# A change to a kernel

A Trainium2 kernel in raw Bass. Each change is traced through the code before it is run; then its result is given, and at the end why.

## The inputs

From the reference program:

~~~python
D_MODEL = 1024
BATCH = 1
SEQ = 1024
DEPTH = 1
HEAD_DIM = 64
N_HEADS = 8
N_KV_HEADS = 2
GQA_GROUP = N_HEADS // N_KV_HEADS
ATTN_WIDTH = N_HEADS * HEAD_DIM
KV_WIDTH = N_KV_HEADS * HEAD_DIM
POOL_WIDTH = D_MODEL // 2
POOL_WINDOWS = (2, 4, 8, 16)
N_POOL_GROUPS = len(POOL_WINDOWS)
POOL_GROUP_DIM = POOL_WIDTH // N_POOL_GROUPS
MAX_POOL_WINDOW = max(POOL_WINDOWS)
IN_WIDTH = ATTN_WIDTH + 2 * KV_WIDTH + POOL_WIDTH
MIX_WIDTH = ATTN_WIDTH + POOL_WIDTH
WINDOW = 128
BLOCK = 128
ROT_DIM = HEAD_DIM // 4
ROPE_THETA = 500000.0
D_FF = 4 * D_MODEL
N_MOD = 6
EPS = 1e-6
MAX_START = 1024
kernel_name = "hybrid_swa_sink_pool_adaln_block"
_drawn_inputs = setup_inputs
def setup_inputs(seed: int = 0) -> dict:
    key = jax.random.key(seed)
    ks = jax.random.split(key, 20)
    f32 = jnp.float32
    nrm = lambda k, shape, s: jax.random.normal(k, shape, f32) * s
    x = nrm(ks[0], (BATCH, SEQ, D_MODEL), 1.0)
    c = nrm(ks[1], (BATCH, D_MODEL), 1.0)
    start = jax.random.randint(ks[2], (BATCH, 1), 0, MAX_START, dtype=jnp.int32)
    positions = (start + jnp.arange(SEQ, dtype=jnp.int32)[None, :]).astype(jnp.int32)
    return {
        "x": x,
        "c": c,
        "positions": positions,
        "w_ada": nrm(ks[3], (DEPTH, D_MODEL, N_MOD * D_MODEL), 0.5 * D_MODEL ** -0.5),
        "b_ada": nrm(ks[4], (DEPTH, N_MOD * D_MODEL), 0.01),
        "norm1_g": 1.0 + nrm(ks[5], (DEPTH, D_MODEL), 0.05),
        "w_in": nrm(ks[6], (DEPTH, D_MODEL, IN_WIDTH), D_MODEL ** -0.5),
        "q_norm_g": 1.0 + nrm(ks[7], (DEPTH, HEAD_DIM), 0.05),
        "k_norm_g": 1.0 + nrm(ks[8], (DEPTH, HEAD_DIM), 0.05),
        "attn_sinks": nrm(ks[9], (DEPTH, N_HEADS), 0.5),
        "pool_w": nrm(ks[10], (DEPTH, N_POOL_GROUPS, POOL_GROUP_DIM, POOL_GROUP_DIM), POOL_GROUP_DIM ** -0.5),
        "pool_scale": 1.0 + nrm(ks[11], (DEPTH, POOL_WIDTH), 0.1),
        "w_o": nrm(ks[12], (DEPTH, MIX_WIDTH, D_MODEL), MIX_WIDTH ** -0.5),
        "norm2_g": 1.0 + nrm(ks[13], (DEPTH, D_MODEL), 0.05),
        "w_mlp_in": nrm(ks[14], (DEPTH, D_MODEL, D_FF), D_MODEL ** -0.5),
        "w_mlp_out": nrm(ks[15], (DEPTH, D_FF, D_MODEL), D_FF ** -0.5),
    }
def setup_inputs(seed=0):
    import zlib
    import numpy as np
    out = dict(_drawn_inputs(seed))
    spreads = {}
    factors = {'b_ada': 3.505,
     'norm1_g': 5.162,
     'q_norm_g': 8.0,
     'k_norm_g': 8.0,
     'attn_sinks': 200.0,
     'pool_scale': 2.726,
     'norm2_g': 7.256}
    for name, (base, spread) in spreads.items():
        noise = np.random.default_rng([zlib.crc32(name.encode()), seed]).standard_normal(out[name].shape)
        drawn = base * np.exp(spread * noise) if base else spread * noise
        out[name] = __import__('jax').numpy.asarray(drawn.astype(out[name].dtype))
    for name, factor in factors.items():
        out[name] = (out[name] * factor).astype(out[name].dtype)
    return out
~~~

## The kernel

This version passes the check below. Parts that the changes do not touch are left out, as marked.

~~~python
from contextlib import ExitStack
import concourse.bass as bass
import numpy as np
from concourse import mybir
P = 128
F32 = mybir.dt.float32
F32R = mybir.dt.float32r
BF16 = mybir.dt.bfloat16
I32 = mybir.dt.int32
ALU = mybir.AluOpType
ACT = mybir.ActivationFunctionType
AX_X = mybir.AxisListType.X
HEAD_DIM = 64
# ... lines 14 to 22 left out
SH1, SC1, G1, SH2, SC2, G2 = range(6)
# ... lines 24 to 33 left out
def build(nc, x, c, positions, w_ada, b_ada, norm1_g, w_in, q_norm_g, k_norm_g, attn_sinks,
          pool_w, pool_scale, w_o, norm2_g, w_mlp_in, w_mlp_out, out):
    S, D = x.shape[1], x.shape[2]
    IN = w_in.shape[2]
    FF = w_mlp_in.shape[2]
    NH = attn_sinks.shape[1]
    PW = pool_scale.shape[1]
    AW = NH * HEAD_DIM
    KVW = (IN - AW - PW) // 2
# ... lines 43 to 46 left out
    KD = D // P
    NBLK = FF // FB
    NK = KD // 2
# ... lines 50 to 52 left out
    QKV = AW + 2 * KVW
# ... lines 54 to 57 left out
    wada = w_ada[0].rearrange("(p k) n -> p k n", k=KD)
# ... lines 59 to 62 left out
    with ExitStack() as ctx:
        def sem(name):
            return ctx.enter_context(nc.semaphore(name))
        def sb(name, shape, dt=F32):
            return ctx.enter_context(nc.sbuf_tensor(name, shape, dt))
        KB = 1024
        def over(name, shape, at, dt=F32):
            with ExitStack() as hold:
                if at:
                    hold.enter_context(nc.sbuf_tensor(name + "_below", [P, at // 4], F32))
                return hold.enter_context(nc.sbuf_tensor(name, shape, dt))
        ident = sb("ident", [P, P])
        ones = sb("ones", [P, P])
        small = sb("small", [P, 256])
        cols = sb("cols", [P, 72])
        a1, b1, a2, b2 = (small[:, 8 * j:8 * j + 8] for j in range(4))
        silu = small[:, 32:40]
# ... lines 80 to 96 left out
        AT_SLOTS, AT_RAW, AT_ACC, AT_R, AT_H, AT_TOP = 0, 32 * KB, 48 * KB, 52 * KB, 132 * KB, 196 * KB
        slots = over("slots", [P, NT, D], AT_SLOTS)
        raw = over("raw", [P, RING, 1024], AT_RAW)
        acc = over("acc", [P, D], AT_ACC)
        with ExitStack() as mix_ctx:
            mix_ctx.enter_context(nc.sbuf_tensor("below_mix", [P, AT_R // 4], F32))
            def mb(name, shape, dt=F32):
                return mix_ctx.enter_context(nc.sbuf_tensor(name, shape, dt))
# ... lines 105 to 117 left out
            usb = mb("u_rows", [P, 2, PW])
# ... lines 119 to 142 left out
        TL = over("t_sums_lo", [P, 3, NK, HS], AT_SLOTS, F32R)
        TH = over("t_sums_hi", [P, 3, NK, HS], AT_R + 36 * KB, F32R)
# ... lines 145 to 160 left out
        act_scr = nc.dram_tensor("act_scratch", [7, NBLK, P, HS], F32, kind="Internal").ap()
        x2_scr = nc.dram_tensor("x2_scratch", [NT, P, D], F32, kind="Internal").ap()
        psum = ctx.enter_context(nc.psum_tensor("psum", [P, 8, 512], F32))
        windows = psum[:, 1:3, 0:2 * BAND].rearrange("p b (g s) -> p b g s", s=BAND)
        def bank(j):
# ... lines 166 to 175 stand in the diff
            stream += [(job, k) for k in range(KD)]
        stream += [("wo", k) for k in range(KD)]
        stream += [("x", k) for k in range(KD)]
        stream += [("w1", 0), ("w1", 1), ("w1", 2), ("w1", 3)]
        place = {piece: n for n, piece in enumerate(stream)}
        assert EARLY % WIDE == RING and (len(stream) - EARLY) % RING == 0
# ... lines 182 to 187 stand in the diff
        def buffer_of(n):
            if n < EARLY:
# ... lines 190 to 196 left out
        c_in, rows_in, params_in = sem("c_in"), sem("rows_in"), sem("params_in")
        x_in = [sem("x_in0"), sem("x_in1")]
        ident_made = sem("ident_made")
        rows_turned = sem("rows_turned")
        cols_ready = sem("cols_ready")
# ... lines 202 to 206 left out
        posf_ready = sem("posf_ready")
        mask_ready = sem("mask_ready")
        mod_summed = sem("mod_summed")
# ... lines 210 to 216 stand in the diff
        wqkv_hi, wqkv_lo = sem("wqkv_hi"), sem("wqkv_lo")
        wo_hi = sem("wo_hi")
# ... lines 219 to 221 left out
        h_half, h_hi, h_lo = [sem("h_half0"), sem("h_half1")], sem("h_hi"), sem("h_lo")
        u_done, u_kept = sem("u_done"), sem("u_kept")
        band_done, pooled_kept, pout_done, pout_kept = sem("band_done"), sem("pooled_kept"), sem("pout_done"), sem("pout_kept")
        carry_added, carry_kept = sem("carry_added"), sem("carry_kept")
        q_done, kv_done = sem("q_done"), sem("kv_done")
# ... lines 227 to 257 left out
        block = ctx.enter_context(nc.Block())
        def hT(t):
# ... lines 260 to 265 stand in the diff
            return bank(7) if kv == 0 and i < NT - 2 else bank(0)
        def p_blocks(i, kv, blk=None):
# ... lines 268 to 273 left out
        HEAD = 2
# ... lines 275 to 279 left out
        HEAD_QUAD = {"C11": "A11", "C21": "A12", "C12": "S1", "C22": "A22"}
# ... lines 281 to 284 left out
        DOWN = ("P1", "P6", "P2", "P7", "P5", "P4", "P3")
# ... lines 286 to 334 left out
        def raw2_landed(eng, n):
            loads = sum(1 + len(W2_LOADS[step_name(m)]) for m in range(n % RAWS2, n + 1, RAWS2))
            eng.wait_ge(raw2_in[n % RAWS2], 16 * loads)
        def w2_summed_by(eng, n):
            if step_name(n) in ("P6", "P5", "P4", "P3"):
                eng.wait_ge(w2_summed, sum(step_name(m) in ("P6", "P5", "P4", "P3") for m in range(n + 1)))
        POOL_STEPS = (0, 2, 4)
        def op2_made(eng, n):
            if n in POOL_STEPS:
                eng.wait_ge(op2_lo_pool, POOL_STEPS.index(n) + 1)
            else:
                eng.wait_ge(op2_lo_dve, n + 1 - sum(m < n for m in POOL_STEPS))
        class Chain:
            def __init__(self, eng, s, base=0):
                self.eng, self.s, self.n, self.base = eng, s, 0, base
            def step(self, ins):
                ins.then_inc(self.s, 1)
                self.n += 1
            def wait(self):
                self.eng.wait_ge(self.s, self.base + self.n)
        def x2_part(i):
            return 0 if i < 4 else 1 if i < 7 else 2
        def landed(eng, piece):
            n = place[piece]
            buf, use, _ = buffer_of(n)
            eng.wait_ge(raw_in[buf], 16 * use)
            return piece_at(n)
        def wo_lo_made(eng, k):
            if k in WO_DVE:
                eng.wait_ge(wo_lo_dve, WO_DVE.index(k) + 1)
            else:
                eng.wait_ge(wo_lo_pool, WO_POOL.index(k) + 1)
        def freed(eng, n):
            before = buffer_of(n)[2]
            if before < 0:
# ... lines 370 to 376 stand in the diff
                eng.wait_ge(x2_ready, k + 1)
            elif kind == "wo":
                wo_lo_made(eng, k)
            else:
                eng.wait_ge({"wu": wu_lo, "wqkv": wqkv_lo}[kind], k + 1)
        def source(kind, k):
            if kind == "wu":
                return win[:, 2 * k:2 * k + 2, QKV:IN]
            if kind == "wqkv":
                return win[:, k, 0:QKV]
            if kind == "wo":
                return wo[:, k, :]
            if kind == "x":
                return x_rows[k * P:(k + 1) * P, :]
# ... lines 391 to 399 stand in the diff
            if kind == "w1":
                return a.rearrange("p (k n) -> p k n", k=4)
            return a
        rows = pr[:, 0, :, :].rearrange("p h n -> p (h n)")[:, 0:P]
        posi = pr[:, 1, :, :].rearrange("p h n -> p (h n)")[:, 0:P].bitcast(I32)
        scale_row = pr[:, 1, :, :].rearrange("p h n -> p (h n)")[:, 512:1024]
        cin = small[:, 192:200]
        acc_sc = squares[:, :]
# ... lines 408 to 410 left out
        def _(sp):
            def load(n):
                kind, k = stream[n]
                freed(sp, n)
# ... lines 415 to 427 stand in the diff
            sp.dma_start(scale_row, pool_scale.to_broadcast([P, PW])).then_inc(params_in, 16)
            sp.dma_start(poolw[:, :, :], pool_w[0].rearrange("g c d -> c g d")).then_inc(params_in, 16)
# ... lines 430 to 440 left out
            for n in range(place[("wo", 0)], len(stream)):
                kind, k = stream[n]
                if (kind, k) == ("wo", 4):
                    sp.wait_ge(kv_done, NT)
                    sp.dma_start(g1b[:, :], b_ada[:, G1 * D:G1 * D + D].to_broadcast([P, D])).then_inc(g1_in, 16)
# ... lines 446 to 459 left out
            def load_g2(k):
# ... lines 461 to 464 left out
                if k == KD:
                    sp.dma_start(g2in[:, :], b_ada[:, G2 * D:G2 * D + D].to_broadcast([P, D])).then_inc(g2_in, 16)
                else:
                    sp.dma_start(g2in[:, :], source("g2", k)).then_inc(g2_in, 16)
            def store_head(b, quad):
                c_ = {q: c for c, q in HEAD_QUAD.items()}
# ... lines 471 to 557 left out
            for j in range(4):
                sp.wait_ge(y_mixed, Y_COUNT["Y12", j])
                sp.dma_start(out_rows[j * P:(j + 1) * P, HS:D], yU[:, j, :]).then_inc(out_quad[2], 16)
# ... lines 561 to 564 left out
        def _(act):
            act.wait_ge(c_in, 16)
            nc.scalar.activation(ctmp, cin, ACT.Exp, scale=-1.0).then_inc(exp_c, 1)
            act.dma_start(rows[0:48, :], b_ada[0].rearrange("(j p) -> j p", p=P)).then_inc(rows_in, 16)
            act.dma_start(rows[48:56, :], norm1_g[0].rearrange("(j p) -> j p", p=P)).then_inc(rows_in, 16)
            act.dma_start(rows[56:64, :], norm2_g[0].rearrange("(j p) -> j p", p=P)).then_inc(rows_in, 16)
            act.dma_start(posi[64:72, :], positions[0].rearrange("(j p) -> j p", p=P)).then_inc(rows_in, 16)
            def square_x(t):
                act.wait_ge(x_in[t % 2], 16 * (t // 2 + 1))
                if t >= 1:
                    act.wait_ge(x_squared, t)
                if t >= 4:
                    act.wait_ge(qk_sums, t - 1)
                nc.scalar.activation(junk if t < 4 else junk_late, xh[:, t % 2, :], ACT.Square,
                                     accum_out=ssx[:, t:t + 1]).then_inc(x_squared, 1)
            def scale_x(t):
# ... lines 581 to 594 stand in the diff
                elif t == 2:
                    act.wait_ge(kv_done, 1)
                act.wait_ge(h_half[h], t + 1)
                nc.scalar.copy(hT(t)[0][:, 4 * h:4 * h + 4, :], xh[:, t % 2, 512 * h:512 * h + 512]
                               .rearrange("p (k n) -> p k n", n=P)).then_inc(h_hi, 1)
            def hi_wu(j):
                a = landed(act, ("wu", j))
                nc.scalar.copy(wih[:, 2 * j:2 * j + 2, QKV:IN], a.rearrange("p (k n) -> p k n", k=2)).then_inc(wu_hi, 1)
            def hi_wqkv(k):
                a = landed(act, ("wqkv", k))
                nc.scalar.copy(wih[:, k, 0:QKV], a[:, 0:QKV]).then_inc(wqkv_hi, 1)
            square_x(0)
            square_x(1)
# ... lines 608 to 627 stand in the diff
                    act.wait_ge(pv_done, 2 * i + kv - 1)
                for blk in range(1 if i == 0 else 2):
                    nc.scalar.copy(pTh[:, kv, blk, :, :].rearrange("p h q -> p (h q)"), bank(4 + blk)).then_inc(pT_hi, 1)
# ... lines 631 to 652 left out
            def hi_qk(i):
# ... lines 654 to 660 left out
                nc.scalar.copy(kT[:, :, 0, i % 2, :],
                               psum[:, 2, 0:NKV * P].rearrange("p (g n) -> p g n", g=NKV)).then_inc(qk_hi, 1)
            def keep_pout(i):
                act.wait_ge(pout_done, i + 1)
                nc.scalar.copy(slots[:, i, D - PW:D], bank(7)).then_inc(pout_kept, 1)
            def hi_wo(k):
                a = landed(act, ("wo", k))
                nc.scalar.copy(woh[:, k, :], a).then_inc(wo_hi, 1)
            def hi_mix(i, h):
# ... lines 670 to 675 left out
                nc.scalar.copy(mTh[:, 4 * h:4 * h + 4, :],
                               slots[:, i, 512 * h:512 * h + 512].rearrange("p (k n) -> p k n", n=P)).then_inc(mix_hi, 1)
            def keep_u(t):
# ... lines 679 to 685 stand in the diff
                    act.wait_ge(qk_sums, t)
                nc.scalar.activation(squares[:, 0:AW], bank(6), ACT.Square).then_inc(q_squared, 1)
            def square_kv(t):
                act.wait_ge(kv_done, t + 1)
                if t >= 1:
                    act.wait_ge(qk_sums, t)
                nc.scalar.activation(squares[:, AW:AW + KVW], psum[:, 3, 0:KVW], ACT.Square).then_inc(kv_squared, 1)
            def hi_v(t):
                if t >= 4:
                    act.wait_ge(pv_done, 2 * (t - 2))
                nc.scalar.copy(vv[:, t % 4, :, 0, :],
                               psum[:, 3, KVW:2 * KVW].rearrange("p (g d) -> p g d", g=NKV)).then_inc(v_hi, 1)
            def keep_pooled(t):
                act.wait_ge(band_done, t + 1)
                if t < 2:
                    act.wait_ge(x_squared, t + 3)
                nc.scalar.copy(pooledT[:, :].rearrange("p (b g s) -> p b g s", b=2, s=P),
                               windows[:, :, :, 0:P]).then_inc(pooled_kept, 1)
            def sines():
                act.wait_ge(angles_ready, 1)
                for j, at in ((1, 0), (2, 0), (0, ANG), (3, ANG)):
# ... lines 707 to 720 stand in the diff
            keep_pout(0)
            square_x(3)
# ... lines 723 to 725 left out
            scale_x(3)
            keep_u(2)
# ... lines 728 to 940 left out
            for b in range(HEAD, NBLK):
                last = b + 1 == NBLK
# ... lines 943 to 968 left out
        def _(dve):
            own_d = Chain(dve, own["dve"])
            v = nc.vector
            v.memset(ones[:, :], 1.0).then_inc(ident_made, 1)
            dve.wait_ge(exp_c, 1)
            own_d.step(v.tensor_scalar(ctmp, ctmp, 1.0, None, ALU.add))
            own_d.wait()
            own_d.step(v.reciprocal(ctmp, ctmp))
            own_d.wait()
            own_d.step(v.tensor_tensor(silu, cin, ctmp, ALU.mult))
            own_d.wait()
            def add_piece(target_acc, piece, k, done):
                a = landed(dve, piece)
                if k == 0:
                    v.tensor_scalar(target_acc, a, silu[:, 0:1], None, ALU.mult).then_inc(done, 1)
                else:
                    v.scalar_tensor_tensor(out=target_acc, in0=a, scalar=silu[:, k:k + 1], in1=target_acc,
                                           op0=ALU.mult, op1=ALU.add).then_inc(done, 1)
            def angles():
                a0, a1_, a2_ = (ang[:, j * ANG:(j + 1) * ANG] for j in range(3))
                a3 = ang[:, 3 * ANG:4 * ANG]
                inv = (np.float32(ROPE_THETA) ** (-np.arange(0, ROT_DIM, 2, dtype=np.float32) / np.float32(ROT_DIM)))
                for f in range(HALF):
                    ins = v.tensor_scalar(a0.rearrange("p (t f) -> p t f", f=HALF)[:, :, f], cols[:, 64:72],
                                          float(inv[f]), None, ALU.mult)
                own_d.step(ins)
                own_d.wait()
                own_d.step(v.tensor_scalar(a1_, a0, float(1 / (2 * np.pi)), ROUND_MAGIC, ALU.mult, ALU.add))
                own_d.wait()
                own_d.step(v.tensor_scalar(a2_, a1_, -ROUND_MAGIC, None, ALU.add))
                own_d.wait()
                for part in (TWO_PI_1, TWO_PI_2, TWO_PI_3):
                    own_d.step(v.scalar_tensor_tensor(out=a0, in0=a2_, scalar=-part, in1=a0, op0=ALU.mult, op1=ALU.add))
                    own_d.wait()
                own_d.step(v.tensor_scalar(a0, a0, PI_LIMIT, -PI_LIMIT, ALU.min, ALU.max))
                own_d.wait()
                own_d.step(v.tensor_scalar(a3, a0, -1.0, None, ALU.mult))
                own_d.wait()
# ... lines 1007 to 1050 stand in the diff
                    ins = v.tensor_scalar(xh[:, t % 2, k * P:(k + 1) * P], xT_banks(t)[:, k * P:(k + 1) * P],
# ... lines 1052 to 1058 stand in the diff
            def lo_wu(j):
                a = landed(dve, ("wu", j))
                dve.wait_ge(wu_hi, j + 1)
                v.tensor_tensor(wil[:, 2 * j:2 * j + 2, QKV:IN], a.rearrange("p (k n) -> p k n", k=2),
                                wih[:, 2 * j:2 * j + 2, QKV:IN].bitcast(F32), ALU.subtract).then_inc(wu_lo, 1)
            def lo_wqkv(k):
# ... lines 1065 to 1086 stand in the diff
                    dve.wait_ge(pT_hi, p_blocks(i, kv, blk))
                    v.tensor_tensor(pTl[:, kv, blk, :, :].rearrange("p h q -> p (h q)"), bank(4 + blk),
                                    pTh[:, kv, blk, :, :].rearrange("p h q -> p (h q)").bitcast(F32),
                                    ALU.subtract).then_inc(pT_lo, 1)
            def maxes(i, kv):
# ... lines 1092 to 1104 left out
                own_d.wait()
                own_d.step(v.scalar_tensor_tensor(out=mr[:, g], in0=mx[:, g], scalar=-1.0, in1=rq(i)[:, g],
                                                  op0=ALU.mult, op1=ALU.mult))
                own_d.wait()
                own_d.step(v.tensor_tensor(negm[:, g], mr[:, g], nsink[:, g], ALU.min))
                own_d.wait()
                v.tensor_tensor(earg[:, g], sink[:, g], negm[:, g], ALU.add).then_inc(max_ready, 1)
            def dens(i, kv):
# ... lines 1113 to 1115 left out
                own_d.wait()
# ... lines 1117 to 1137 left out
            def add_carry(t):
                dve.wait_ge(pooled_kept, t + 1)
                c4 = carry[:, :, :].rearrange("p (b g) s -> p b g s", b=2)
                if t >= 1:
                    head = pooledT[:, :].rearrange("p (b g s) -> p b g s", b=2, s=P)[:, :, :, 0:MAX_WINDOW]
                    dve.wait_ge(carry_kept, t)
                    v.tensor_tensor(head, head, c4, ALU.add).then_inc(carry_added, 1)
                    dve.wait_ge(carry_added, t)
                v.tensor_copy(c4, windows[:, :, :, P:BAND]).then_inc(carry_kept, 1)
            def add_job_pieces(pieces):
                for n in pieces:
# ... lines 1149 to 1155 stand in the diff
            def sum_qk(t):
                dve.wait_ge(q_squared, t + 1)
                dve.wait_ge(kv_squared, t + 1)
                v.tensor_reduce(ssq, squares[:, 0:AW + KVW]
                                .rearrange("p (h d) -> p h d", d=HEAD_DIM), AX_X, ALU.add).then_inc(qk_sums, 1)
            def gain_q(t):
# ... lines 1162 to 1164 left out
                v.tensor_tensor(qkn[:, 0:NH, :], bank(6).rearrange("p (h d) -> p h d", d=HEAD_DIM),
                                bcast(gqk[:, 0, :], 1, NH), ALU.mult).then_inc(q_gained, 1)
            def norm_k(t):
# ... lines 1168 to 1175 left out
                v.tensor_tensor(vv[:, t % 4, :, 1, :],
                                psum[:, 3, KVW:2 * KVW].rearrange("p (g d) -> p g d", g=NKV),
                                vv[:, t % 4, :, 0, :].bitcast(F32), ALU.subtract).then_inc(v_lo, 1)
            dve.wait_ge(params_in, 16 * 5)
            own_d.step(v.tensor_scalar(nsink, sink, -1.0, None, ALU.mult))
            v.tensor_tensor(poolw[:, :, :].rearrange("p g d -> p (g d)"),
                            poolw[:, :, :].rearrange("p g d -> p (g d)"), scale_row, ALU.mult).then_inc(poolw_ready, 1)
            own_d.step(v.tensor_scalar(gqk[:, 0, :], gqk[:, 0, :], SCALE, None, ALU.mult))
# ... lines 1184 to 1190 stand in the diff
            add_carry(0)
            lo_h(2, 0)
            lo_h(2, 1)
# ... lines 1194 to 1199 left out
            for t in range(2, NT):
                maxes(t - 2, 0)
# ... lines 1202 to 1210 stand in the diff
                        own_d.step(v.scalar_tensor_tensor(out=a2, in0=a2, scalar=1.0, in1=cols[:, 56:64],
                                                          op0=ALU.add, op1=ALU.mult))
                        own_d.wait()
# ... lines 1214 to 1250 left out
            def make_x2(i):
                dve.wait_ge(wo_used, 2 * i + 2)
                v.tensor_tensor(slots[:, i, :], banks(1 if i % 2 else 6), g1b[:, :], ALU.mult).then_inc(x2_gated, 1)
                a = landed(dve, ("x", i))
                dve.wait_ge(x2_gated, i + 1)
# ... lines 1256 to 1262 stand in the diff
                if k == 0:
                    v.tensor_scalar(acc[:, :], g2in[:, :], silu[:, 0:1], None, ALU.mult).then_inc(job_summed, 1)
                else:
# ... lines 1266 to 1272 stand in the diff
            maxes(NT - 2, 0)
            lo_wo(2)
# ... lines 1275 to 1278 left out
            lo_wo(4)
            lo_qk(NT - 1)
# ... lines 1281 to 1291 stand in the diff
            lo_mix(2, 0)
            maxes(NT - 1, 0)
# ... lines 1294 to 1307 left out
            def sum_pair(j):
# ... lines 1309 to 1314 left out
                at = slice(j * P, (j + 1) * P)
                b12, b22 = h2F[:, NK + j, 1, 0:NK, :], h2F[:, NK + j, 1, NK:KD, :]
                own_d.step(v.tensor_tensor(TF[:, 0, :, at], b12, f32(h2T[:, j, 0, 0:NK, :]), ALU.subtract))
                own_d.wait()
                v.tensor_tensor(TF[:, 0, :, at], TF[:, 0, :, at], f32(h2T[:, j, 1, 0:NK, :]), ALU.subtract).then_inc(t_made, 1)
                dve.wait_ge(t_made, 2 * j + 1)
                v.tensor_tensor(TF[:, 1, :, at], b22, TF[:, 0, :, at], ALU.subtract).then_inc(t_made, 1)
            def by_tile(a):
                return a.rearrange("p k (i s) -> p i k s", s=P)
            def sum_fourth():
# ... lines 1325 to 1329 left out
                own_d.wait()
# ... lines 1331 to 1467 left out
            def gather(n, j):
                name, first = DOWN[n], 4 * (n % 2)
# ... lines 1470 to 1686 left out
        def _(pe):
            mm = nc.tensor.matmul
            def tr(o, i, rows_=P):
                return nc.tensor.transpose(o, i, ident[0:rows_, 0:rows_])
            def three(o, wh, wl, ah, al, first, last, adds=False):
                mm(o, wh, ah, start=first, stop=False, skip_group_check=adds)
                mm(o, wh, al, start=False, stop=False, skip_group_check=adds)
                return mm(o, wl, ah, start=False, stop=last, skip_group_check=adds)
            def turn_x(t):
                pe.wait_ge(x_scaled, t + 1)
# ... lines 1697 to 1719 stand in the diff
                if kv:
                    pe.wait_ge(pT_lo, p_blocks(i, 0))
# ... lines 1722 to 1740 left out
            def score(i, kv):
# ... lines 1742 to 1745 left out
                else:
                    pe.wait_ge(h_half[1], 3)
# ... lines 1748 to 1757 left out
            def project_u(t):
                if t >= 1:
                    pe.wait_ge(u_kept, t)
                if t >= 3:
                    pe.wait_ge(attn_kept, 2 * (t - 2))
                project(bank(0), QKV, IN, t, u=True).then_inc(u_done, 1)
# ... lines 1764 to 1785 left out
            def pool_windows(t):
                pe.wait_ge(u_kept, t + 1)
# ... lines 1788 to 1791 left out
                elif t + 1 < NT:
                    pe.wait_ge(h_half[0], t + 2)
                    pe.wait_ge(h_half[1], t + 2)
                else:
                    pe.wait_ge(qk_lo, t)
                for j in range(NP):
                    ins = mm(windows[:, j // 2, j % 2, :], usb[:, t % 2, j * P:(j + 1) * P], band[:, j, :],
                             start=True, stop=True)
                ins.then_inc(band_done, 1)
            pe.wait_ge(ident_made, 2)
# ... lines 1802 to 1825 stand in the diff
            pool_out(0)
            pe.wait_ge(v_lo, 1)
            project(psum[:, 3, 0:2 * KVW], AW, QKV, 1).then_inc(kv_done, 1)
            turn_qk(0)
            project_u(2)
# ... lines 1831 to 1833 left out
            for t in range(2, NT):
                if t >= 3:
                    project_u(t)
                if t in (3, 5):
                    pe.wait_ge(job_summed, 8 * (t // 2))
                    pe.wait_ge(carry_kept, t)
# ... lines 1840 to 1846 stand in the diff
                else:
                    turn_qk(t - 1)
                pe.wait_ge(q_gained, t)
                project(bank(6), 0, AW, t).then_inc(q_done, 1)
                if t == 2:
                    for h in range(2):
                        pe.wait_ge(h_half[h], 4)
# ... lines 1854 to 1859 left out
                project(psum[:, 3, 0:2 * KVW], AW, QKV, t).then_inc(kv_done, 1)
# ... lines 1861 to 1864 left out
                pe.wait_ge(u_kept, t + 1)
# ... lines 1866 to 1869 left out
            def project_out(i, k):
                pair = 1 if i % 2 else 6
                if k == 0:
# ... lines 1873 to 1879 stand in the diff
                if i == 0:
# ... lines 1881 to 1883 left out
                for n in range(2):
                    ins = three(bank(pair + n), mTh[:, k, :], mTl[:, k, :], woh[:, k, 512 * n:512 * n + 512],
# ... lines 1886 to 1909 left out
            def gate_rows(pair):
                for n in range(2):
                    ins = mm(bank(pair + n), ones[:, :], acc[:, 512 * n:512 * n + 512], start=True, stop=True)
                ins.then_inc(mod_turned, 1)
# ... lines 1914 to 1962 left out
            def up_product(b, name):
# ... lines 1964 to 1972 left out
                elif b < HEAD + 2:
                    pe.wait_ge(head_relu, max(n + 1 for n, out_ in enumerate(HEAD_OUT) if HEAD_BANK[out_] == o))
                elif name == "P1":
                    pe.wait_ge(c11_relu, kept_count(b - 2))
                else:
                    pe.wait_ge(up_mixed, mix_count(b - 2, {"P6": "U3", "P5": "C12", "P4": "C21"}[name]))
# ... lines 1979 to 1985 stand in the diff
                        x = {"P5": 0, "P6": 1, "P4": 2}[name]
                        h, l, to = TH[:, x, k, :], TL[:, x, k, :], bank(o)
                    else:
                        i, kk = {"P1": (0, k), "P2": (0, NK + k), "P3": (NK, NK + k), "P7": (NK, k)}[name]
                        h, l = h2T[:, i:i + 4, 0, kk, :], h2T[:, i:i + 4, 1, kk, :]
                        to = bank(o).rearrange("p (i s) -> p i s", s=P)
# ... lines 1992 to 2003 left out
            for b in range(2):
                for c_ in ("C11", "C21"):
# ... lines 2006 to 2009 left out
                    head_half(b, c_, "A" + c_[1] + "2", early, NK, False, True).then_inc(head_done, 1)
# ... lines 2011 to 2026 left out
            for b in range(HEAD, NBLK):
                for name in UP_NEXT:
                    up_product(b, name)
                    n = b - HEAD - KD - 1
                    if n in (0, 1) and name == "P6":
                        at = 3 if b % 2 else 7
# ... lines 2033 to 2035 left out
            def down_tile(n, j):
                name, p, f = step_name(n), n // NBLK, n % NBLK
                first = 4 * (p % 2)
# ... lines 2039 to 2052 left out
                cut = slice(j * P, (j + 1) * P)
# ... lines 2054 to 2077 left out
~~~

## The check

Each version is built for the chip and then run in the instruction-level simulator with its race detector on. The run must end, and the outputs must be finite and agree with the reference within bounds. A version can fail by a data race, a semaphore race, a deadlock, NaN or inf, wrong values, a read of memory that it has not written, or a refusal by the build. The simulator fills memory that was never written with NaN and refuses most reads of bytes that still belong to an earlier tile.

## Change 1, to the kernel above

~~~diff
--- before.py
+++ after.py
@@ -166,10 +166,12 @@
             return psum[:, j, :]
         def banks(j):
             return psum[:, j:j + 2, :].rearrange("p b n -> p (b n)")
-        stream = [("sh1", k) for k in range(KD)]
-        stream += [("sc1", k) for k in range(KD)]
-        stream += [("wu", k) for k in range(KD // 2)]
-        stream += [("wqkv", k) for k in range(KD)]
+        stream = []
+        for h in range(2):
+            stream += [("sh1", 4 * h + j) for j in range(4)]
+            stream += [("sc1", 4 * h + j) for j in range(4)]
+            stream += [("wu", 2 * h + j) for j in range(2)]
+            stream += [("wqkv", 4 * h + j) for j in range(4)]
         EARLY = len(stream)
         WIDE = RING + NT
         for job in ("sh2", "sc2", "g1"):
@@ -182,6 +184,7 @@
         EARLY_USE = EARLY // WIDE + 1
         MLP_USE = EARLY_USE + (len(stream) - 4 - EARLY) // RING
         WO_POOL, WO_DVE = (0, 5, 6), (1, 2, 3, 4, 7)
+        SC1_DVE = 6
         JOB_LOADS = (4, 4, 4, 3, 4, 4, 1, 0)
         adaln_jobs = ("sh2", "sc2", "g1", "g2")
         mod_of = {"sh1": SH1, "sc1": SC1, "g1": G1, "sh2": SH2, "sc2": SC2, "g2": G2}
@@ -210,7 +213,8 @@
         job_summed = sem("job_summed")
         g1_in = sem("g1_in")
         mod_turned = sem("mod_turned")
-        sc1_turned = sem("sc1_turned")
+        cols_summed = sem("cols_summed")
+        sc1_used = sem("sc1_used")
         mod_taken = sem("mod_taken")
         a1_ready = sem("a1_ready")
         wu_hi, wu_lo = sem("wu_hi"), sem("wu_lo")
@@ -260,6 +264,10 @@
             return (hT1[:, 0, :, :], hT1[:, 1, :, :]) if t == 1 else (hTh, hTl)
         def rq(t):
             return rqs[:, NHD_ROOTS * (t % 3):NHD_ROOTS * (t % 3) + NHD_ROOTS]
+        def h_count(t, h):
+            return (2 * h + t if t < 2 else 2 * t + h) + 1
+        def u_bank(t):
+            return bank(4 if t == 1 else 0)
         def xT_banks(t):
             return banks({0: 6, 1: 4, 2: 4}.get(t, 1))
         def attn_bank(i, kv):
@@ -370,7 +378,10 @@
                 return
             kind, k = stream[before]
             if kind in ("sh1", "sc1"):
-                eng.wait_ge(mod_summed, k + 1 + (KD if kind == "sc1" else 0) + (kind == "sc1" and k == KD - 1))
+                if kind == "sc1" and k >= SC1_DVE:
+                    eng.wait_ge(sc1_used, k - SC1_DVE + 1)
+                else:
+                    eng.wait_ge(mod_summed, 16 * (k // 4) + 8 * (kind == "sc1") + 2 * (k % 4) + 2)
             elif kind in adaln_jobs:
                 eng.wait_ge(job_summed, KD * adaln_jobs.index(kind) + k + 1)
             elif kind == "x":
@@ -391,9 +402,12 @@
             if kind == "w1":
                 return w1[:, NK * (k % 2):NK * (k % 2) + NK, FB * (k // 2):FB * (k // 2) + FB]
             m = mod_of[kind]
+            if kind in ("sh1", "sc1"):
+                at = m * D + 512 * (k // 4)
+                return wada[:, 2 * (k % 4):2 * (k % 4) + 2, at:at + 512]
             return wada[:, k, m * D:(m + 1) * D]
         def target(kind, a):
-            if kind == "wu":
+            if kind in ("wu", "sh1", "sc1"):
                 return a.rearrange("p (k n) -> p k n", k=2)
             if kind == "wqkv":
                 return a[:, 0:QKV]
@@ -415,13 +429,13 @@
                 sp.dma_start(target(kind, piece_at(n)), source(kind, k)).then_inc(raw_in[buffer_of(n)[0]], 16)
             def load_x(t):
                 if t >= 2:
-                    sp.wait_ge(h_lo, 2 * (t - 1))
+                    sp.wait_ge(h_lo, h_count(t - 2, 1))
                 sp.dma_start(xh[:, t % 2, :], x_rows[t * P:(t + 1) * P, :]).then_inc(x_in[t % 2], 16)
             sp.dma_start(cin, c[0].rearrange("(p k) -> p k", k=KD)).then_inc(c_in, 16)
             first_job = place[("sh2", 0)]
             for n in range(first_job):
                 load(n)
-                if n == 7:
+                if n == 3:
                     load_x(0)
                     load_x(1)
             load_x(2)
@@ -581,14 +595,14 @@
                 act.wait_ge(x_root, max(t, 1))
                 nc.scalar.activation(xh[:, t % 2, :], xh[:, t % 2, :], ACT.Copy,
                                      scale=rx[:, t:t + 1]).then_inc(x_scaled, 1)
-            def make_h_half(t):
-                if t == 0:
-                    act.wait_ge(a1_ready, 2)
+            def make_h_one(h):
+                t = 1
+                act.wait_ge(a1_ready, h + 1)
                 act.wait_ge(x_turned, t + 1)
-                for k in range(NK, KD):
+                for k in range(4 * h, 4 * h + 4):
                     ins = nc.scalar.activation(xh[:, t % 2, k * P:(k + 1) * P], xT_banks(t)[:, k * P:(k + 1) * P],
                                                ACT.Identity, bias=b1[:, k:k + 1], scale=a1[:, k:k + 1])
-                ins.then_inc(h_half[1], 1)
+                ins.then_inc(h_half[h], 1)
             def hi_h(t, h):
                 if t >= 3:
                     act.wait_ge(kv_done, t)
@@ -608,20 +622,20 @@
             scale_x(0)
             scale_x(1)
             hi_wu(0)
+            hi_h(0, 0)
             hi_wu(1)
-            hi_h(0, 0)
-            make_h_half(0)
-            hi_h(0, 1)
+            make_h_one(0)
+            hi_h(1, 0)
+            for k in range(4):
+                hi_wqkv(k)
             hi_wu(2)
             hi_wu(3)
-            for k in range(5):
+            hi_h(0, 1)
+            make_h_one(1)
+            hi_wqkv(4)
+            hi_h(1, 1)
+            for k in range(5, KD):
                 hi_wqkv(k)
-            make_h_half(1)
-            hi_wqkv(5)
-            hi_h(1, 0)
-            hi_wqkv(6)
-            hi_wqkv(7)
-            hi_h(1, 1)
             def hi_pT(i, kv):
                 act.wait_ge(p_turned, 2 * i + kv + 1)
                 if i >= 1:
@@ -679,7 +693,7 @@
                 act.wait_ge(u_done, t + 1)
                 if t >= 2:
                     act.wait_ge(band_done, t - 1)
-                nc.scalar.copy(usb[:, t % 2, :], bank(0)).then_inc(u_kept, 1)
+                nc.scalar.copy(usb[:, t % 2, :], u_bank(t)).then_inc(u_kept, 1)
             def square_q(t):
                 act.wait_ge(q_done, t + 1)
                 if t >= 1:
@@ -707,14 +721,14 @@
                     nc.scalar.activation(trig[:, :, j, :], ang[:, at:at + ANG].rearrange("p (t f) -> p t f", f=HALF),
                                          ACT.Sin).then_inc(trig_ready, 1)
             keep_u(0)
-            square_x(2)
             square_q(0)
             square_kv(0)
             hi_v(0)
+            square_x(2)
+            keep_u(1)
+            scale_x(2)
+            keep_pooled(0)
             sines()
-            scale_x(2)
-            keep_u(1)
-            keep_pooled(0)
             hi_h(2, 0)
             hi_h(2, 1)
             square_q(1)
@@ -1007,44 +1021,37 @@
                 own_d.step(v.tensor_tensor(a3, a3, a0, ALU.max))
                 own_d.wait()
                 v.tensor_scalar(a1_, a3, -1.0, float(np.pi / 2), ALU.mult, ALU.add).then_inc(angles_ready, 1)
-            for n in range(2 * KD):
-                if n >= 1:
-                    dve.wait_ge(mod_summed, n)
-                if n < KD:
-                    add_piece(acc[:, :], ("sh1", n), n, mod_summed)
-                elif n < 2 * KD - 1:
-                    add_piece(acc_sc, ("sc1", n - KD), n - KD, mod_summed)
-                else:
-                    a = landed(dve, ("sc1", KD - 1))
-                    for h in range(2):
-                        cut = slice(512 * h, 512 * h + 512)
-                        v.scalar_tensor_tensor(out=acc_sc[:, cut], in0=a[:, cut], scalar=silu[:, KD - 1:KD],
-                                               in1=acc_sc[:, cut], op0=ALU.mult, op1=ALU.add).then_inc(mod_summed, 1)
-                if n == 4:
-                    dve.wait_ge(rows_in, 16 * 4)
-                    v.tensor_copy(rows[64:72, :], posi[64:72, :]).then_inc(posf_ready, 1)
-                if n == KD + 2:
-                    dve.wait_ge(rows_turned, 1)
-                    v.tensor_copy(cols[:, :], psum[:, 4, 0:72]).then_inc(cols_ready, 1)
-                if n == 2 * KD - 4:
-                    dve.wait_ge(cols_ready, 1)
-                    dve.wait_ge(mod_turned, 1)
-                    v.tensor_reduce(b1, banks(0).rearrange("p (k n) -> p k n", n=P), AX_X, ALU.add).then_inc(mod_taken, 1)
-                    dve.wait_ge(mod_taken, 1)
-                    own_d.step(v.tensor_tensor(b1, b1, cols[:, 8 * SH1:8 * SH1 + 8], ALU.add))
+            summed = 0
+            def add_half(kind, k):
+                nonlocal summed
+                h, a = k // 4, landed(dve, (kind, k))
+                to = (acc if kind == "sh1" else acc_sc)[:, 512 * h:512 * h + 512]
+                for j in range(2):
+                    c_ = 2 * (k % 4) + j
+                    if summed >= 1:
+                        dve.wait_ge(mod_summed, summed)
+                    if c_ == 0:
+                        v.tensor_scalar(to, a[:, 0:512], silu[:, 0:1], None, ALU.mult).then_inc(mod_summed, 1)
+                    else:
+                        v.scalar_tensor_tensor(out=to, in0=a[:, 512 * j:512 * j + 512], scalar=silu[:, c_:c_ + 1],
+                                               in1=to, op0=ALU.mult, op1=ALU.add).then_inc(mod_summed, 1)
+                    summed += 1
+            def shift_1(h):
+                c4 = slice(4 * h, 4 * h + 4)
+                dve.wait_ge(cols_summed, 2 * h + 1)
+                own_d.step(v.tensor_tensor(b1[:, c4], psum[:, 1, 4 * h:4 * h + 4],
+                                           cols[:, 8 * SH1 + 4 * h:8 * SH1 + 4 * h + 4], ALU.add))
             def scale_1(h):
                 c4 = slice(4 * h, 4 * h + 4)
-                dve.wait_ge(sc1_turned, h + 1)
-                own_d.step(v.tensor_reduce(a1[:, c4], bank(2 + h).rearrange("p (k n) -> p k n", n=P), AX_X, ALU.add))
-                own_d.wait()
-                own_d.step(v.tensor_tensor(a1[:, c4], a1[:, c4],
+                dve.wait_ge(cols_summed, 2 * h + 2)
+                own_d.step(v.tensor_tensor(a1[:, c4], psum[:, 2, 4 * h:4 * h + 4],
                                            cols[:, 8 * SC1 + 4 * h:8 * SC1 + 4 * h + 4], ALU.add))
                 own_d.wait()
                 v.scalar_tensor_tensor(out=a1[:, c4], in0=a1[:, c4], scalar=1.0, in1=cols[:, 48 + 4 * h:52 + 4 * h],
                                        op0=ALU.add, op1=ALU.mult).then_inc(a1_ready, 1)
             def make_h(t, h):
                 if t == 0:
-                    dve.wait_ge(a1_ready, 1)
+                    dve.wait_ge(a1_ready, h + 1)
                 if h == 0:
                     dve.wait_ge(x_turned, t + 1)
                 for k in range(4 * h, 4 * h + 4):
@@ -1052,7 +1059,7 @@
                                           a1[:, k:k + 1], b1[:, k:k + 1], ALU.mult, ALU.add)
                 ins.then_inc(h_half[h], 1)
             def lo_h(t, h):
-                dve.wait_ge(h_hi, 2 * t + h + 1)
+                dve.wait_ge(h_hi, h_count(t, h))
                 v.tensor_tensor(hT(t)[1][:, 4 * h:4 * h + 4, :],
                                 xh[:, t % 2, 512 * h:512 * h + 512].rearrange("p (k n) -> p k n", n=P),
                                 hT(t)[0][:, 4 * h:4 * h + 4, :].bitcast(F32), ALU.subtract).then_inc(h_lo, 1)
@@ -1065,22 +1072,45 @@
                 a = landed(dve, ("wqkv", k))
                 dve.wait_ge(wqkv_hi, k + 1)
                 v.tensor_tensor(wil[:, k, 0:QKV], a[:, 0:QKV], wih[:, k, 0:QKV].bitcast(F32), ALU.subtract).then_inc(wqkv_lo, 1)
+            add_half("sh1", 0)
+            add_half("sh1", 1)
+            dve.wait_ge(rows_in, 16 * 4)
+            v.tensor_copy(rows[64:72, :], posi[64:72, :]).then_inc(posf_ready, 1)
+            add_half("sh1", 2)
+            add_half("sh1", 3)
+            dve.wait_ge(rows_turned, 1)
+            v.tensor_copy(cols[:, :], psum[:, 4, 0:72]).then_inc(cols_ready, 1)
+            dve.wait_ge(cols_ready, 1)
+            angles()
+            for k in range(4):
+                add_half("sc1", k)
+            shift_1(0)
             scale_1(0)
             make_h(0, 0)
-            scale_1(1)
             lo_wu(0)
             lo_h(0, 0)
             lo_wu(1)
+            add_half("sh1", 4)
+            lo_h(1, 0)
+            lo_wqkv(0)
+            lo_wqkv(1)
+            add_half("sh1", 5)
+            lo_wqkv(2)
+            lo_wqkv(3)
+            add_half("sh1", 6)
+            add_half("sh1", 7)
+            for k in range(4, SC1_DVE):
+                add_half("sc1", k)
+            shift_1(1)
+            scale_1(1)
+            make_h(0, 1)
+            lo_wu(2)
             lo_h(0, 1)
-            lo_wu(2)
             lo_wu(3)
-            for k in range(4):
+            lo_wqkv(4)
+            lo_h(1, 1)
+            for k in range(5, KD):
                 lo_wqkv(k)
-            make_h(1, 0)
-            for k in range(4, KD):
-                lo_wqkv(k)
-            lo_h(1, 0)
-            lo_h(1, 1)
             def lo_pT(i, kv):
                 nb = 1 if i == 0 else 2
                 for blk in range(nb):
@@ -1149,7 +1179,7 @@
                     if n >= 1:
                         dve.wait_ge(job_summed, n)
                     if n in (8, 16):
-                        dve.wait_ge(mod_turned, n // 8 + 1)
+                        dve.wait_ge(mod_turned, n // 8)
                     add_piece(acc[:, :], (adaln_jobs[n // 8], n % 8), n % 8, job_summed)
             early_pieces = ([], [], range(4, 6), [], range(11, 13), range(15, 16), range(18, 20), range(22, 24))
             late_pieces = (range(0, 4), [], range(6, 8), range(8, 11), range(13, 15), range(16, 18), range(20, 22), [])
@@ -1184,7 +1214,6 @@
             own_d.wait()
             gain_q(0)
             sum_qk(0)
-            angles()
             norm_k(0)
             make_h(2, 0)
             make_h(2, 1)
@@ -1202,9 +1231,9 @@
                 add_job_pieces(early_pieces[t])
                 if t in (3, 5):
                     dst, m = (b2, SH2) if t == 3 else (a2, SC2)
-                    dve.wait_ge(mod_turned, t // 2 + 1)
+                    dve.wait_ge(mod_turned, t // 2)
                     v.tensor_reduce(dst, banks(1).rearrange("p (k n) -> p k n", n=P), AX_X, ALU.add).then_inc(mod_taken, 1)
-                    dve.wait_ge(mod_taken, t // 2 + 1)
+                    dve.wait_ge(mod_taken, t // 2)
                     own_d.step(v.tensor_tensor(dst, dst, cols[:, 8 * m:8 * m + 8], ALU.add))
                     own_d.wait()
                     if t == 5:
@@ -1256,7 +1285,7 @@
                 v.tensor_tensor(slots[:, i, :], slots[:, i, :], a, ALU.add).then_inc(x2_ready, 1)
             def add_g2(k):
                 if k == 0:
-                    dve.wait_ge(mod_turned, 4)
+                    dve.wait_ge(mod_turned, 3)
                 else:
                     dve.wait_ge(job_summed, 24 + k)
                 dve.wait_ge(g2_in, 16 * (k + 1))
@@ -1266,7 +1295,7 @@
                     v.scalar_tensor_tensor(out=acc[:, :], in0=g2in[:, :], scalar=silu[:, k:k + 1], in1=acc[:, :],
                                            op0=ALU.mult, op1=ALU.add).then_inc(job_summed, 1)
             def keep_g2(n, at):
-                dve.wait_ge(mod_turned, 5 + n)
+                dve.wait_ge(mod_turned, 4 + n)
                 dve.wait_ge(g2_in, 16 * (KD + 1))
                 v.tensor_tensor(g2b[:, HS * n:HS * n + HS], bank(at), g2in[:, HS * n:HS * n + HS],
                                 ALU.add).then_inc(mod_taken, 1)
@@ -1281,11 +1310,11 @@
             dens(NT - 2, 1)
             lo_pT(NT - 2, 0)
             lo_wo(7)
-            dve.wait_ge(mod_turned, 4)
+            dve.wait_ge(mod_turned, 3)
             dve.wait_ge(g1_in, 16)
             v.tensor_tensor(g1b[:, :], banks(1), g1b[:, :], ALU.add).then_inc(mod_taken, 1)
             lo_mix(1, 0)
-            dve.wait_ge(mod_taken, 4)
+            dve.wait_ge(mod_taken, 3)
             make_x2(0)
             lo_mix(1, 1)
             lo_pT(NT - 2, 1)
@@ -1697,23 +1726,27 @@
                 for k in range(KD):
                     ins = tr(xT_banks(t)[:, k * P:(k + 1) * P], xh[:, t % 2, k * P:(k + 1) * P])
                 ins.then_inc(x_turned, 1)
-            def keep_clock(n, at):
+            def keep_clock(n, at, c_=0):
                 for _ in range(n):
-                    mm(psum[:, at, 0:P], ident[:, :], ident[:, :], start=True, stop=True)
+                    mm(psum[:, at, c_:c_ + P], ident[:, :], ident[:, :], start=True, stop=True)
             def turn_sums(o, sums):
                 for k in range(o.shape[1] // P):
                     ins = tr(o[:, k * P:(k + 1) * P], sums[:, k * P:(k + 1) * P])
                 return ins
-            def project(o, a, b, t, u=False):
-                for k in range(KD):
+            def project_half(o, a, b, t, half, u=False):
+                for k in range(4 * half, 4 * half + 4):
                     if u and k % 4 == 0:
-                        pe.wait_ge(h_lo, 2 * t + k // 4 + 1)
+                        pe.wait_ge(h_lo, h_count(t, half))
                     if t == 0 and u:
                         pe.wait_ge(wu_lo, k // 2 + 1)
                     if t == 0 and not u:
                         pe.wait_ge(wqkv_lo, k + 1)
                     h, l = hT(t)
                     ins = three(o, h[:, k, :], l[:, k, :], wih[:, k, a:b], wil[:, k, a:b], k == 0, k == KD - 1)
+                return ins
+            def project(o, a, b, t, u=False):
+                for h in range(2):
+                    ins = project_half(o, a, b, t, h, u)
                 return ins
             def turn_p(i, kv):
                 pe.wait_ge(normed, 2 * i + kv + 1)
@@ -1802,24 +1835,48 @@
             pe.wait_ge(rows_in, 16 * 4)
             pe.wait_ge(posf_ready, 1)
             tr(psum[:, 4, 0:72], rows[0:72, :], 72).then_inc(rows_turned, 1)
-            pe.wait_ge(mod_summed, KD)
-            turn_sums(banks(0), acc).then_inc(mod_turned, 1)
-            pe.wait_ge(mod_summed, 2 * KD - 5)
+            def column_sum(at, n, a, by, first, last):
+                return mm(psum[:, at, n:n + 1], a, by, start=first, stop=last, skip_group_check=True)
+            def sum_columns(at, sums, h):
+                for n in range(4 * h, 4 * h + 4):
+                    ins = column_sum(at, n, sums[:, n * P:(n + 1) * P], ones[:, 0:1], True, True)
+                ins.then_inc(cols_summed, 1)
+            pe.wait_ge(mod_summed, 8)
+            sum_columns(1, acc, 0)
             keep_clock(8, 2)
             turn_x(0)
             pe.wait_ge(cols_ready, 1)
             turn_x(1)
-            keep_clock(6, 2)
-            for h in range(2):
-                pe.wait_ge(mod_summed, 2 * KD + h)
-                turn_sums(bank(2 + h), acc_sc[:, 512 * h:512 * h + 512]).then_inc(sc1_turned, 1)
-            pe.wait_ge(mod_taken, 1)
+            pe.wait_ge(mod_summed, 12)
+            keep_clock(8, 2)
+            pe.wait_ge(mod_summed, 16)
+            sum_columns(2, acc_sc, 0)
             keep_clock(14, 0)
-            project_u(0)
-            project(bank(6), 0, AW, 0).then_inc(q_done, 1)
-            project(psum[:, 3, 0:2 * KVW], AW, QKV, 0).then_inc(kv_done, 1)
-            project_u(1)
+            project_half(bank(0), QKV, IN, 0, 0, u=True)
+            project_half(u_bank(1), QKV, IN, 1, 0, u=True)
+            project_half(bank(6), 0, AW, 0, 0)
+            project_half(psum[:, 3, 0:2 * KVW], AW, QKV, 0, 0)
+            pe.wait_ge(mod_summed, 24)
+            sum_columns(1, acc, 1)
+            for k in range(SC1_DVE, KD):
+                a = landed(pe, ("sc1", k))
+                for j in range(2):
+                    c_ = 2 * (k % 4) + j
+                    for n in range(4):
+                        ins = column_sum(2, 4 + n, a[:, 512 * j + n * P:512 * j + (n + 1) * P], silu[:, c_:c_ + 1],
+                                         c_ == 2 * (SC1_DVE % 4) and n == 0, False)
+                ins.then_inc(sc1_used, 1)
+            pe.wait_ge(mod_summed, 28)
+            for n in range(4, 8):
+                ins = column_sum(2, n, acc_sc[:, n * P:(n + 1) * P], ones[:, 0:1], False, True)
+            ins.then_inc(cols_summed, 1)
+            keep_clock(14, 1, P)
+            project_half(bank(0), QKV, IN, 0, 1, u=True).then_inc(u_done, 1)
+            project_half(bank(6), 0, AW, 0, 1).then_inc(q_done, 1)
+            project_half(psum[:, 3, 0:2 * KVW], AW, QKV, 0, 1).then_inc(kv_done, 1)
+            project_half(u_bank(1), QKV, IN, 1, 1, u=True).then_inc(u_done, 1)
             pool_windows(0)
+            pe.wait_ge(u_kept, 2)
             turn_x(2)
             pe.wait_ge(q_gained, 1)
             project(bank(6), 0, AW, 1).then_inc(q_done, 1)
@@ -1840,7 +1897,7 @@
                     turn_sums(banks(1), acc).then_inc(mod_turned, 1)
                 score(t - 2, 1)
                 if t in (3, 5):
-                    pe.wait_ge(mod_taken, t // 2 + 1)
+                    pe.wait_ge(mod_taken, t // 2)
                 if t == 2:
                     pe.wait_ge(carry_kept, 2)
                     turn_x(3)
@@ -1873,7 +1930,7 @@
                     if i >= 2:
                         pe.wait_ge(x2_gated, i - 1)
                     elif i == 1:
-                        pe.wait_ge(mod_taken, 4)
+                        pe.wait_ge(mod_taken, 3)
                     else:
                         pe.wait_ge(q_gained, NT)
                         pe.wait_ge(pout_kept, NT)
@@ -1979,7 +2036,7 @@
                 if b == HEAD and name in ("P5", "P6", "P7", "P4"):
                     pe.wait_ge(t_lo, {"P5": 1, "P4": 2, "P6": 3, "P7": 4}[name])
                 if b in (HEAD + KD + 2, HEAD + KD + 3) and name == "P4":
-                    pe.wait_ge(mod_taken, b - HEAD - KD + 3)
+                    pe.wait_ge(mod_taken, b - HEAD - KD + 2)
                 w = w1op[:, w1_slot(b, name), :, :, :]
                 for k in range(NK):
                     if name in ("P5", "P6", "P4"):
~~~

### Trace

1. Hunks in order.
   - Stream: sh1, sc1, wu, wqkv come in two halves.
   - `SC1_DVE = 6`. `sc1_turned` becomes `cols_summed` and `sc1_used`.
   - `h_count`, `u_bank` (bank 4 for t=1).
   - `freed`, `source`, `target`: half-width pieces holding two c-columns.
   - SP: `load_x` waits; `load_x(0)`, `load_x(1)` follow n=3.
   - ACT: `make_h_one`, new order, `keep_u` reads `u_bank`, late square/scale of x2.
   - DVE: `add_half`, `shift_1`, `scale_1` on banks 1 and 2, `angles()` early, interleaved lo work.
   - `mod_turned` and `mod_taken` counts drop by one.
   - PE: `keep_clock` column argument, `project_half`, `column_sum`, banks 0, 1, 2, 3, 4, 6.

2. Stream positions: sh1 0-3 at 0-3, sc1 0-3 at 4-7, wu 0-1 at 8-9, wqkv 0-3 at 10-13, sh1 4-7 at 14-17, sc1 4-7 at 18-21, wu 2-3 at 22-23, wqkv 4-7 at 24-27. EARLY is still 28. `raw` spans 16 KiB, so RING is 4 and WIDE is 12; 28 % 12 = 4 meets the assert. The body of `buffer_of` is left out; a reuse distance of 12 is taken from WIDE.

3. Does `freed` name the right counts? `16 * (k // 4) + 8 * (sc1) + 2 * (k % 4) + 2` gives sh1 0 = 2, sh1 3 = 8, sc1 0 = 10, sc1 3 = 16, sh1 4 = 18, sh1 7 = 24, sc1 5 = 28. DVE adds in that order, two increments a piece. Pieces sc1 6 and 7 are counted by `sc1_used` 1 and 2, which PE raises after reading. The counts match.

4. Operands: `wada[:, 2*(k%4):+2, at:at+512]` is [128,2,512], as is the target of 1024 columns. `c_ = 2*(k%4)+j` selects the silu column. For k=0, j=0 the accumulator is overwritten; the last trip of a half is c_=7. Half 1 of sc1 covers c_ 0-3 on DVE and 4-7 on PE, complete.

5. Can the loading cycle? n=20 and 21 need `lo_wu(0)` and `lo_wu(1)`, n=22 and 23 need `lo_wqkv(0)` and `(1)`, n=24 and 25 need wqkv 2 and 3, n=26 and 27 need sh1 4 and 5. DVE does all of these before `scale_1(1)`, where it waits for PE. PE needs n=20, 21 and mod_summed 24, 28. None waits back on `scale_1(1)`. ACT's `hi_wu(2)`, `hi_wu(3)` need only `lo_wqkv(0)`, `(1)`, whose hi copies come earlier on ACT. No cycle.

6. h counts: `h_count` gives (0,0)=1, (1,0)=2, (0,1)=3, (1,1)=4, (2,0)=5. ACT issues `hi_h` in the order 00, 10, 01, 11, and DVE issues `lo_h` likewise. `load_x(2)` waits 3, `load_x(3)` waits 4, `load_x(4)` waits 6. `h_half[0]` is raised by DVE to 1, then by ACT to 2 after ACT itself waited for 1, so a foreign increment cannot meet the wait. `h_half[1]` follows the same order.

7. Does `make_h_one` see a1 and b1? It waits `a1_ready` h+1. `scale_1` runs `own_d.wait()` after the b1 step and before the increment, so both are written. `make_h(0,h)` waits the same count.

8. PSUM under the half projections. x0 turned lies in banks 6, 7 and x1 in banks 4, 5. Half 0 reads only 6 and 4; PE writes 4 and 6 after `h_lo` 2, which follows both readers. Half 1 reads 7 and 5, untouched by PE meanwhile. The groups in banks 0, 4, 6, 3 stay open but sit in separate banks, and no other matmul starts in those banks in between. `turn_x(2)` rewrites bank 4 after `u_kept` 2. ACT reaches `keep_u(1)` before `scale_x(2)`, so that wait can be met.

9. Written bits in bank 2. The clock matmuls set columns 0-127; `sum_columns` gives 0-3 single start/stop groups. Then c_=4, n=0 starts, clearing the bits of the whole bank (Trainium skill, PSUM page), and n=1..3 without start overwrite clear bits. Later trips c_=5..7 add. The acc_sc sums against ones add with start False. Columns 4-7 are correct. Clearing bits leaves data alone, and DVE read columns 0-3 before mod_summed 24 through `own_d.wait()`. Operands are fp32 SBUF [128,128] by [128,1], legal for the PE.

10. Bank 1. `sum_columns(1, acc, 1)` follows `shift_1(0)` by mod_summed 24. Then `keep_clock(14, 1, P)` writes columns 128-255 of bank 1. What orders it against `shift_1(1)`, which reads `psum[:, 1, 4:8]` on waiting `cols_summed` 3? PE waits only mod_summed 28, which DVE raises just before that read. Nothing orders the pair. The bytes are disjoint, so no value changes. The bank is shared, however, and the Trainium skill's PSUM page says a write and a read of one bank and quadrant at once collide even on disjoint columns. On the likely schedule DVE reads four columns at once after 28, since `cols_summed` 3 came earlier, while PE first runs four fp32 matmuls. The accesses thus probably miss each other in time, though no line guarantees it.

11. acc reuse: sh2's first piece overwrites acc only after DVE waited `cols_summed` 3, so PE has read both halves. acc_sc shares `squares`; ACT writes it after `q_done` 1, later on PE than the last column sum. `pool_windows(0)` writes banks 1 and 2 after `h_lo` 3, hence after both DVE reads.

12. Slots: sc1 6 and 7 probably lie in slot buffers; later writers there follow later PE increments, and PE completes in order.

13. Renumbering: `mod_turned` gives sh2=1, sc2=2, g1=3, g2=4,5. `n // 8` gives 1, 2; `t // 2` gives 1, 2; g1 waits 3; `keep_g2` waits 4+n. `mod_taken` reaches 4 and 5, and `b - HEAD - KD + 2` gives 4 and 5. Consistent.

14. `angles()` moved ahead of the sc1 sums. It reads `cols` after `cols_ready`, and ACT `sines` waits `angles_ready`. Where `ang` lies is left out, so an overlap with live early data cannot be tested. `square_x(2)` still precedes `keep_pooled(0)`, which waits `x_squared` 3.

15. Weighing. Counts, pieces, bits and ordering agree. The riskiest new access is the clock into bank 1 beside `shift_1(1)`: the explicit offset P keeps its bytes apart, but no semaphore separates the bank use. A detector working by bank without regard to time would report a data race; one working by bytes or actual overlap would not. The latter seems somewhat more likely, so a pass is forecast, with the bank conflict as the main alternative.

Verdict before the run: it passes the check (chance of passing: 60 in 100).

### Result

The version failed with a data race.

~~~text
PsumBankConflict: PSUM bank conflict (core 0): PE WRITE(psum) and the earlier DVE READ(psum) both use PSUM bank 1, partitions 0-31, and nothing orders them: the earlier instruction is DVE instruction #67 and engine PE is only synchronized with DVE instructions through #66.
Prior Instruction I-3027 : DVE TensorTensor wait:S[cols_summed]>=3 out=[dt.float32@small_set+12:[[256, 128], [1, 4]]] in=[dt.float32@psum_set+516:[[4096, 128], [1, 4]], dt.float32@cols_set+4:[[72, 128], [1, 4]]] op=AluOpType.add  update:S[own_dve]++1
Current Instruction I-5708 :  PE Matmult out=[dt.float32@psum_set+640:[[4096, 128], [1, 128]]] in=[dt.float32@ident_set:[[128, 128], [1, 128]], dt.float32@ident_set:[[128, 128], [1, 128]]] start_tensor_calc=True stop_tensor_calc=True tile_size=(128, 128) tile_position=(0, 0) 
~~~

## Trying a fix

Step 10 found this fault. PE instruction I-5708 is a matmul of `keep_clock(14, 1, P)`, at bank 1's column 128 (+640); I-3027, DVE #67, is `shift_1(1)` reading columns 4-7 (+516). PE's wait for `mod_summed` 28 reaches only #66. The clock needs a wait that follows that read; `a1_ready` 2 does.

~~~diff
--- before.py
+++ after.py
@@ -1871,4 +1871,5 @@
                 ins = column_sum(2, n, acc_sc[:, n * P:(n + 1) * P], ones[:, 0:1], False, True)
             ins.then_inc(cols_summed, 1)
+            pe.wait_ge(a1_ready, 2)
             keep_clock(14, 1, P)
             project_half(bank(0), QKV, IN, 0, 1, u=True).then_inc(u_done, 1)
~~~

`scale_1(1)` raises `a1_ready` to 2 only after `own_d.wait()` has covered the `shift_1(1)` step, so the clock follows the bank 1 read. No cycle arises: that increment needs `cols_summed` 3 and 4, both raised by earlier PE instructions. No semaphore or count changes. The other printed clocks write banks 2 and 0 before any printed reader. The risk left is a later fault that this one hid, such as the early `angles()` writing `ang`, whose place is left out. Chance of passing: 80 in 100.

The patched version passed the check.

The pass confirms that the wait on `a1_ready` removes the conflict and that no second fault failed the run; the patched version was not run on a chip. The patch cures the fault, with somewhat more order than needed: the 14 clock matmuls now also wait for `scale_1(1)`, and give up their possible overlap with it. The clock and its bank stay as the change set them. Where `ang` lies is still left out of the printed code, so that the early `angles()` overwrites nothing live rests on this pass alone.

## Why change 1 failed

The deciding rule is on the Trainium skill's PSUM page: accesses by two engines need ordering by bank and quadrant, and disjoint columns do not help.

Before the change, `pe.wait_ge(mod_taken, 1)` stood ahead of `keep_clock(14, 0)`, and DVE raised that count on its reduction out of `banks(0)` into `b1`. The change removed that wait.

On a chip, overlapping accesses raise `PSUM_COLLISION` and can spoil the read. The code permits that overlap; how often it happens is not run.

The trace in hindsight. Step 10 wrote "Nothing orders the pair", then softened it with "The accesses thus probably miss each other in time". Step 15 built the forecast on that, supposing that a checker "working by bytes or actual overlap" was more likely.

That was assumed without a check. The check lists a data race as a failure, and the PSUM page gives bank and quadrant as the unit. A missing order settles the failure on every schedule, whatever the four intervening matmuls cost.

Step 15's "the explicit offset P keeps its bytes apart" is true but gives no protection, as step 10 itself had said. Step 10's "so no value changes" is false for a chip, where a colliding read can return wrong data although the columns differ. Step 15's "Counts, pieces, bits and ordering agree" is false as to the ordering, since step 10 had found a pair with none. The counts in steps 3, 6, 9 and 13 stand on recount, and the patched version passed with all of them unchanged.

To carry over. When filler matmuls or another new access move into a PSUM bank and 32-partition quadrant that a second engine also accesses, find the semaphore wait, or the chain of waits, by which the later access follows the completion of the earlier one. Neither disjoint columns nor likely timing replaces it.
